# A change to a kernel

A Trainium2 kernel in Tile. Each change is traced through the code before it is run; then its result is given, and at the end why.

## The inputs

From the reference program:

~~~python
D_MODEL = 1024
BATCH = 1
SEQ = 1024
DEPTH = 1
DEC_BATCH = 1
DEC_SEQ = 1024
PAST_LEN = 128
N_MEM = 256
DA_HEADS = 4
DA_DH = D_MODEL // 16
DA_DV = 2 * DA_DH
DA_W = DA_HEADS * DA_DV
CV_W = D_MODEL // 4
CONV_K = 3
MX_HEADS = 4
MX_DH = D_MODEL // 16
MX_W = MX_HEADS * MX_DH
MIX_W = DA_W + CV_W + MX_W
QK_W = 2 * DA_HEADS * DA_DH
SPLITS = (QK_W, QK_W, DA_W, DA_W, CV_W, CV_W, CV_W, CV_W, MX_W, MX_W)
IN_W = sum(SPLITS)
ROPE_THETA = 500000.0
ROT_DIM = DA_DH // 4
Q_BLOCK = 128
ALPHA = (2 * DEPTH) ** 0.25
BETA = (8 * DEPTH) ** -0.25
LN_EPS = 1e-5
kernel_name = "hybrid_diffattn_shortconv_memxattn_encoder"
_first_inputs = setup_inputs
_narrow_inputs = setup_inputs
~~~

The reference program's inputs, by name, type and shape:

~~~text
x_prompt: float32 [1, 1024, 1024]
x_sample: float32 [1, 1024, 1024]
mem_prompt: float32 [1, 256, 1024]
mem_sample: float32 [1, 256, 1024]
in_ln_g: float32 [1024]
in_ln_b: float32 [1024]
w_in: float32 [1, 1024, 3584]
w_mem_kv: float32 [1, 1024, 512]
lam_q1: float32 [1, 64]
lam_k1: float32 [1, 64]
lam_q2: float32 [1, 64]
lam_k2: float32 [1, 64]
subln_g: float32 [1, 128]
conv_w: float32 [1, 3, 256]
w_o: float32 [1, 1024, 1024]
ln_g: float32 [1, 1024]
ln_b: float32 [1, 1024]
~~~

## The kernel

This version passes the check below.

~~~python
import heapq
import math
from contextlib import ExitStack
import numpy as np
import concourse.bass as bass
import concourse.tile as tile
from concourse import mybir
from concourse.masks import make_identity
from concourse._compat import with_exitstack
F32 = mybir.dt.float32
F32R = mybir.dt.float32r
AF = mybir.ActivationFunctionType
ALU = mybir.AluOpType
AX = mybir.AxisListType
PSUM = bass.MemoryType.PSUM
DRAM = bass.MemoryType.DRAM
P = 128
D = 1024
S = 1024
HS = 512
KB = D // P
H = 4
DH = 64
NMEM = 256
ROT = 16
THETA = 500000.0
ALPHA = 2.0 ** 0.25
EPS = 1e-5
LAM_INIT = 0.8 - 0.6 * math.exp(0.0)
QSCALE = DH ** -0.5
Q0, K0, V0, G0 = 0, 512, 1024, 1536
CB, CC, CH, CG = 2048, 2304, 2560, 2816
QM, GM = 3072, 3328
MKV = 3584
SETS = (("A", 1), ("B", 1), ("N", 6), ("V", 4), ("G", 4), ("CB", 2), ("CC", 2), ("CH", 2), ("CG", 2),
        ("QM", 2), ("GM", 2), ("MK", 2), ("MV", 2))
TILE = {}
for _n, _c in SETS:
    for _j in range(_c):
        TILE[_n, _j] = len(TILE)
NT = len(TILE)
def column_order():
    hc = np.arange(8)[:, None] * DH
    tiles = []
    for off in (0, ROT // 2):
        x = (hc + off + np.arange(ROT // 2)[None, :]).reshape(-1)
        tiles.append(np.concatenate([Q0 + x, K0 + x]))
    rest = (hc + ROT + np.arange(DH - ROT)[None, :]).reshape(-1)
    tiles.extend(np.concatenate([Q0 + rest, K0 + rest]).reshape(6, P))
    for base, n in ((V0, 4), (G0, 4), (CB, 2), (CC, 2), (CH, 2), (CG, 2), (QM, 2), (GM, 2), (MKV, 4)):
        for j in range(n):
            tiles.append(base + j * P + np.arange(P))
    return np.concatenate(tiles)
def rope_tables():
    inv = (np.float32(THETA) ** (-np.arange(0, ROT, 2, dtype=np.float32) / np.float32(ROT))).astype(np.float32)
    ang = np.arange(S, dtype=np.float32)[:, None] * inv[None, :]
    out = np.zeros((2, P, 2, HS), np.float32)
    for i, f in enumerate((np.cos, np.sin)):
        t = f(ang).astype(np.float32).T
        full = np.tile(t, (16, 1))
        full[:64] *= np.float32(QSCALE)
        out[0, :, i] = full[:, :HS]
        out[1, :, i] = full[:, HS:]
    return out
class Flow:
    def __init__(self):
        self.t, self.n, self.due = 0.0, 0, []
    def pe(self, ns):
        self.t += ns
        while self.due and self.due[0][0] <= self.t:
            heapq.heappop(self.due)[2]()
    def after(self, ns, fn):
        done = []
        def once():
            if not done:
                done.append(True)
                fn()
        self.n += 1
        heapq.heappush(self.due, (self.t + ns, self.n, once))
        return once
    def flush(self):
        while self.due:
            self.t = max(self.t, self.due[0][0])
            heapq.heappop(self.due)[2]()
@with_exitstack
def encoder(ctx, tc, x0, x1, xt1, memt, wt, wo, cols, lam4, rope, ln_rows, y0, y1):
    nc = tc.nc
    X, Y = (x0, x1), (y0, y1)
    fl = Flow()
    after = fl.after
    ctx.enter_context(tc.manual_schedule())
    pool = ctx.enter_context(tc.tile_pool(name="sb", bufs=1))
    dram = ctx.enter_context(tc.tile_pool(name="dr", bufs=1, space=DRAM))
    psS = ctx.enter_context(tc.tile_pool(name="psS", bufs=2, space=PSUM))
    psF = ctx.enter_context(tc.tile_pool(name="psF", bufs=1, space=PSUM))
    psT = ctx.enter_context(tc.tile_pool(name="psT", bufs=1, space=PSUM))
    psO = ctx.enter_context(tc.tile_pool(name="psO", bufs=1, space=PSUM))
    BUFS = dict(wraw=2, wh=2, wl=2, raw=2, kst=3, qraw=2, qd=3, vh=2, vl=2, e0=8, e1=2, th=2, tl=2,
                ev=4, gt=2, og=2, sq=1, rb=1, xt=2, cu=1, cy=1, small=16)
    def sb(shape, dt, tag, name):
        return pool.tile(shape, dt, tag=tag, name=name, bufs=BUFS.get(tag, 1))
    dma = nc.sync.dma_start
    V, G, A, T = nc.vector, nc.gpsimd, nc.scalar, nc.tensor
    def hi_of(out, x, scale=1.0):
        G.tensor_scalar(out, x, scale, 1.0, op0=ALU.mult, op1=ALU.mult)
    def lo_of(out, x, hi, eng=None):
        (eng or V).tensor_tensor(out, x, hi.bitcast(F32), op=ALU.subtract)
    def flat(t, offset, ap):
        return bass.AP(tensor=t.tensor, offset=t.offset + offset, ap=ap)
    const = {}
    def constants():
        ident = const["ident"] = pool.tile([P, P], F32, name="ident")
        make_identity(nc, ident)
        ones = const["ones"] = pool.tile([P, 1], F32, name="ones")
        G.memset(ones, 1.0)
        mhalf = const["mhalf"] = pool.tile([P, 8], F32, name="mhalf")
        G.memset(mhalf, -0.5)
        ccol = const["ccol"] = pool.tile([P, 32], F32, name="ccol")
        dma(ccol, cols)
        lamt = const["lamt"] = sb([P, 4, DH], F32, "rb", "lamt")
        dma(lamt, flat(lam4, 0, [[0, P], [DH, 4], [1, DH]]))
    def small_constants():
        ccol, lamt = const["ccol"], const["lamt"]
        gain = const["gain"] = pool.tile([P, 1], F32, name="gain")
        V.tensor_scalar(gain, ccol[:, 22:23], 0.5 * (1.0 - LAM_INIT), None, op0=ALU.mult)
        cwh = const["cwh"] = pool.tile([P, 2, 3], F32, name="cwh")
        V.tensor_scalar(cwh, ccol[:, 16:22].rearrange("p (j k) -> p j k", j=2), 0.5, None, op0=ALU.mult)
        lpr = sb([P, 2, DH], F32, "sq", "lpr")
        V.tensor_tensor(lpr[:, 0], lamt[:, 0], lamt[:, 1], op=ALU.mult)
        V.tensor_tensor(lpr[:, 1], lamt[:, 2], lamt[:, 3], op=ALU.mult)
        ls = pool.tile([P, 2], F32, name="ls")
        V.reduce_sum(ls, lpr, axis=AX.X)
        le = pool.tile([P, 2], F32, name="le")
        A.activation(le, ls, AF.Exp)
        lam = const["lam"] = pool.tile([P, 1], F32, name="lam")
        V.tensor_scalar(lam, le[:, 0:1], le[:, 1:2], LAM_INIT, op0=ALU.subtract, op1=ALU.add)
    def dt_(shape, name):
        return dram.tile(shape, F32, name=name)
    qk_d = [dt_([16, DH, S], f"qk{g}") for g in range(2)]
    g_d = [dt_([H, P, S], f"gate{g}") for g in range(2)]
    qm_d = [dt_([2, P, S], f"qm{g}") for g in range(2)]
    gm_d = [dt_([2, P, S], f"gm{g}") for g in range(2)]
    km_d = dt_([2, P, 2 * NMEM], "km")
    vm_d = dt_([4, P, NMEM], "vm")
    mix_d = [[dt_([KB, P, HS], f"mix{g}_{i}") for i in range(2)] for g in range(2)]
    st_d = dt_([2, S], "st")
    stats = [pool.tile([P, 8, 2], F32, name=f"st{g}") for g in range(2)]
    hT = {}
    def new_hT(half):
        for k in range(KB):
            for n in "hl":
                hT[n, k, half] = sb([P, HS], F32R, f"{n}{k}_{half}", f"hT{n}{k}_{half}")
    def row_stats(g, t, xt):
        st = stats[g]
        bs = sb([P, 2, 6], F32, "small", "bs")
        for j in range(2):
            V.bn_stats(bs[:, j, :], xt[:, j * HS:(j + 1) * HS])
        mv = sb([P, 2], F32, "small", "mv")
        V.bn_aggr(mv, bs)
        ve = sb([P, 1], F32, "small", "ve")
        G.tensor_scalar(ve, mv[:, 1:2], 1.0, EPS, op0=ALU.mult, op1=ALU.add)
        G.tensor_tensor(st[:, t, 1:2], ve, const["mhalf"][:, 0:1], op=ALU.pow)
        G.tensor_scalar(st[:, t, 0:1], mv[:, 0:1], -1.0, 1.0, op0=ALU.mult, op1=ALU.mult)
    xs = []
    def load_x(t):
        xs.append(sb([P, D], F32, ("kst", "kst", "kst", "qd", "qd", "qd", "e1", "e1")[t], "x"))
        dma(xs[t], X[0][t * P:(t + 1) * P, :])
    def norm_tile(t):
        st = stats[0]
        V.tensor_scalar(xs[t], xs[t], st[:, t, 0:1], st[:, t, 1:2], op0=ALU.add, op1=ALU.mult)
    def norm_transpose(half, kb):
        gcol, bcol = const["ccol"][:, 0:8], const["ccol"][:, 8:16]
        pt = psT.tile([P, HS], F32, tag="t", name="pt")
        for i in range(4):
            T.transpose(pt[:, i * P:(i + 1) * P], xs[4 * half + i][:, kb * P:(kb + 1) * P], const["ident"])
        hf = sb([P, HS], F32, "xt", "hf")
        A.activation(hf, pt, AF.Identity, bias=bcol[:, kb:kb + 1], scale=gcol[:, kb:kb + 1])
        hi_of(hT["h", kb, half], hf)
        lo_of(hT["l", kb, half], hf, hT["h", kb, half])
        fl.pe(440)
    def stats_step(t):
        x = sb([P, D], F32, "cu" if t % 2 else "cy", "xs")
        dma(x, X[1][t * P:(t + 1) * P, :])
        def run():
            row_stats(1, t, x)
            if t == 7:
                for i in range(2):
                    after(2000, lambda i=i: dma(flat(st_d, i * S, [[1, P], [P, 8]]), stats[1][:, :, i]))
        after(5000, run)
    def second_norm(half, gap):
        gcol, bcol = const["ccol"][:, 0:8], const["ccol"][:, 8:16]
        rows = sb([P, 2, HS], F32, "cu" if half else "cy", "strow")
        dma(rows, flat(st_d, half * HS, [[0, P], [S, 2], [1, HS]]))
        new_hT(half)
        c = slice(half * HS, half * HS + HS)
        def step(kb):
            x = sb([P, HS], F32, "xt", "xt")
            dma(x, xt1[kb * P:(kb + 1) * P, c])
            hi, lo = hT["h", kb, half], hT["l", kb, half]
            after(2300, lambda: V.tensor_tensor(x, x, rows[:, 0], op=ALU.add))
            after(3000, lambda: G.tensor_tensor(x, x, rows[:, 1], op=ALU.mult))
            after(4100, lambda: A.activation(x, x, AF.Identity, bias=bcol[:, kb:kb + 1], scale=gcol[:, kb:kb + 1]))
            after(4800, lambda: hi_of(hi, x))
            after(5400, lambda: lo_of(lo, x, hi))
        for kb in range(KB):
            after(kb * gap, lambda kb=kb: step(kb))
    raws, split = {}, {}
    def weights_load(key):
        if key not in raws:
            raw = sb([P, D], F32, "wraw", "wraw")
            dma(raw, wt[TILE[key]])
            raws[key] = raw
    def weights_split(key):
        if key not in split:
            weights_load(key)
            raw = raws.pop(key)
            wh = sb([P, D], F32R, "wh", "wh")
            wl = sb([P, D], F32R, "wl", "wl")
            hi_of(wh, raw)
            lo_of(wl, raw, wh, G)
            split[key] = wh, wl
    class Fillers:
        def __init__(self, items):
            self.items = items
            self.i = self.k = self.bank = 0
            self.tiles = [(it[0], it[1]) if it[0] not in ("do", "out") else None for it in items]
        def done(self):
            return self.i >= len(self.items)
        def ahead(self, i):
            out = []
            for key in self.tiles[i:]:
                if key is not None and (not out or out[-1] != key):
                    out.append(key)
                if len(out) == 3:
                    break
            return out
        def step(self):
            while not self.done() and self.items[self.i][0] == "do":
                self.items[self.i][1]()
                self.i += 1
            if self.done():
                return False
            name, j, g, half = self.items[self.i]
            if name == "out":
                outs[8 * g + j].passes(half, self.k)
                self.k += 1
                if self.k == KB:
                    self.i += 1
                    self.k = 0
                return True
            key = (name, j)
            if self.k == 0:
                keys = self.ahead(self.i)
                for old in [o for o in split if o not in keys[:2]]:
                    del split[old]
                weights_split(key)
                self.keys = keys
                self.ps = self.next_bank(f"p{name}")
            wh, wl = split[key]
            kb, ps = self.k, self.ps
            k = slice(kb * P, (kb + 1) * P)
            if name in ("MK", "MV"):
                hh, hl = memh[kb][:, 0], memh[kb][:, 1]
            else:
                hh, hl = hT["h", kb, half], hT["l", kb, half]
            T.matmul(ps, wh[:, k], hh, start=kb == 0, stop=False)
            T.matmul(ps, wh[:, k], hl, start=False, stop=False)
            T.matmul(ps, wl[:, k], hh, start=False, stop=kb == KB - 1)
            self.k += 1
            if self.k == 1:
                if len(self.keys) > 1:
                    weights_split(self.keys[1])
                if len(self.keys) > 2:
                    weights_load(self.keys[2])
            if self.k == KB:
                self.i += 1
                self.k = 0
                EVAC[name](ps, j, g, half)
            fl.pe(650)
            return True
        def next_bank(self, name):
            self.bank ^= 1
            return psF.tile([P, HS], F32, tag=f"f{self.bank}", name=name)
        def side_bank(self, shape, name):
            return psF.tile(shape, F32, tag=f"f{self.bank ^ 1}", name=name)
        def left(self):
            return sum(KB for it in self.items[self.i:] if it[0] != "do") - self.k
    def store(dst, src, ns=1500):
        after(ns, lambda: dma(dst, src))
    rot = {}
    def evac_a(ps, j, g, half):
        cs = sb([P, 2, HS], F32, "raw", "cs")
        dma(cs, rope[half])
        t = [sb([P, HS], F32, "ev", f"rt{i}") for i in range(2)]
        V.tensor_tensor(t[0], ps, cs[:, 0], op=ALU.mult)
        V.tensor_tensor(t[1], ps, cs[:, 1], op=ALU.mult)
        rot["a"] = cs, t
    def evac_b(ps, j, g, half):
        cs, t = rot["a"]
        u = [sb([P, HS], F32, "ev", f"ru{i}") for i in range(2)]
        V.tensor_tensor(u[0], ps, cs[:, 1], op=ALU.mult)
        V.tensor_tensor(u[1], ps, cs[:, 0], op=ALU.mult)
        def join():
            G.tensor_tensor(t[0], t[0], u[0], op=ALU.subtract)
            G.tensor_tensor(t[1], u[1], t[1], op=ALU.add)
            for i in range(2):
                store(qk_d[g][:, 48 + 8 * i:56 + 8 * i, half * HS:half * HS + HS], t[i], 2500)
        after(1500, join)
    def evac_n(ps, j, g, half):
        s = sb([P, HS], F32, "ev", "qks")
        A.activation(s, ps, AF.Copy, scale=QSCALE if j < 3 else 1.0)
        r, i = 0, j // 3
        while r < P:
            n, o = divmod((j % 3) * P + r, 48)
            cnt = min(48 - o, P - r)
            store(qk_d[g][8 * i + n, o:o + cnt, half * HS:half * HS + HS], s[r:r + cnt, :])
            r += cnt
    vhl = {}
    def evac_v(ps, j, g, half):
        s = sb([P, HS], F32, "ev", "vs")
        A.activation(s, ps, AF.Copy)
        if half == 0:
            vhl[g, j] = (sb([P, 8, P], F32R, "vh", "vh"), sb([P, 8, P], F32R, "vl", "vl"))
        vh, vl = (t[:, 4 * half:4 * half + 4, :] for t in vhl[g, j])
        def turn():
            pt = fillers.side_bank([P, 4, P], "pvt")
            for i in range(4):
                T.transpose(pt[:, i, :], s[:, i * P:(i + 1) * P], const["ident"])
            A.activation(vh, pt, AF.Copy)
            lo_of(vl, pt, vh)
            fl.pe(440)
        extra.append((fl.t + 2000, turn))
    def silu2(out, ps):
        th = sb([P, HS], F32, "ev", "tanh")
        A.activation(th, ps, AF.Tanh, scale=0.5)
        V.scalar_tensor_tensor(out, th, 1.0, ps, op0=ALU.add, op1=ALU.mult)
    def evac_gate(dst):
        def go(ps, j, g, half):
            s = sb([P, HS], F32, "ev", "gs")
            silu2(s, ps)
            store(dst[g][j, :, half * HS:half * HS + HS], s, 2500)
        return go
    def evac_qm(ps, j, g, half):
        s = sb([P, HS], F32, "ev", "qms")
        A.activation(s, ps, AF.Copy, scale=QSCALE)
        store(qm_d[g][j, :, half * HS:half * HS + HS], s)
    cv = {}
    def evac_cc(ps, j, g, half):
        s = sb([P, HS], F32, "ev", "ccs")
        A.activation(s, ps, AF.Copy)
        cv["c", half] = s
    def evac_ch(ps, j, g, half):
        if half == 0:
            cv["u"] = sb([P, S + 2], F32, "cu", "u")
            G.memset(cv["u"][:, 0:1], 0.0)
            G.memset(cv["u"][:, S + 1:S + 2], 0.0)
        u = cv["u"]
        V.tensor_tensor(u[:, 1 + half * HS:1 + half * HS + HS], ps, cv["c", half], op=ALU.mult)
        if half == 1:
            y = cv["y"] = sb([P, S], F32, "cy", "yc")
            cwh = const["cwh"]
            G.tensor_scalar(y, u[:, 0:S], cwh[:, j, 0:1], 1.0, op0=ALU.mult, op1=ALU.mult)
            V.scalar_tensor_tensor(y, u[:, 1:S + 1], cwh[:, j, 1:2], y, op0=ALU.mult, op1=ALU.add)
            V.scalar_tensor_tensor(y, u[:, 2:S + 2], cwh[:, j, 2:3], y, op0=ALU.mult, op1=ALU.add)
    def evac_cb(ps, j, g, half):
        y = cv["y"][:, half * HS:half * HS + HS]
        V.tensor_tensor(y, ps, y, op=ALU.mult)
    def evac_cg(ps, j, g, half):
        s2 = sb([P, HS], F32, "ev", "s2")
        silu2(s2, ps)
        y = cv["y"]
        def join():
            G.tensor_tensor(s2, s2, y[:, half * HS:half * HS + HS], op=ALU.mult)
            store(mix_d[g][half][4 + j], s2, 2000)
        after(2000, join)
    memh = []
    def load_mem(kb):
        raw = sb([P, HS], F32, ("th", "tl", "og", "gt")[kb % 4], "mraw")
        dma(raw, memt[kb])
        memh.append([sb([P, 2, HS], F32R, "e0", "memh"), raw])
    def split_mem(kb):
        t, raw = memh[kb]
        A.activation(t[:, 0], raw, AF.Copy)
        lo_of(t[:, 1], raw, t[:, 0])
        memh[kb] = t
    def evac_mk(ps, j, g, half):
        s = sb([P, HS], F32, "ev", "mks")
        A.activation(s, ps, AF.Copy)
        store(km_d[j], s)
    def evac_mv(ps, j, g, half):
        s = sb([P, HS], F32, "ev", "mvs")
        A.activation(s, ps, AF.Copy)
        def turn():
            pt = fillers.side_bank([P, 4, P], "pmt")
            for i in range(4):
                T.transpose(pt[:, i, :], s[:, i * P:(i + 1) * P], const["ident"])
            o = sb([P, 4, P], F32, "ev", "mvo")
            A.activation(o, pt, AF.Copy)
            fl.pe(440)
            store(vm_d.rearrange("t p c -> p t c")[:, :, j * P:(j + 1) * P], o)
        extra.append((fl.t + 2000, turn))
    EVAC = dict(A=evac_a, B=evac_b, N=evac_n, V=evac_v, G=evac_gate(g_d), CB=evac_cb, CC=evac_cc, CH=evac_ch,
                CG=evac_cg, QM=evac_qm, GM=evac_gate(gm_d), MK=evac_mk, MV=evac_mv)
    extra = []
    def run_extra(force=False):
        while extra and (force or 4 <= fillers.k):
            due = min(extra, key=lambda x: x[0])
            if not force and due[0] > fl.t:
                return
            extra.remove(due)
            due[1]()
    class Job:
        def __init__(self, g, h, half):
            self.g, self.h, self.half = g, h, half
            self.mem = h is None
            self.tiles, self.qd, self.k, self.late = [], {}, None, []
        def load_keys(self):
            g, h = self.g, self.h
            if self.mem:
                self.kraw = sb([P, 4, NMEM], F32, "raw", "kmraw")
                for i in range(2):
                    dma(self.kraw[i * DH:(i + 1) * DH],
                        flat(km_d, g * NMEM, [[2 * NMEM, DH], [DH * 2 * NMEM, 4], [1, NMEM]]))
                self.vraw = sb([P, 2, NMEM], F32, "raw", "vmraw")
                dma(self.vraw, vm_d[2 * g:2 * g + 2].rearrange("t p c -> p t c"))
            else:
                self.kraw = []
                for c in range(2):
                    raw = sb([P, S], F32, "raw", "kraw")
                    dma(raw, flat(qk_d[g], (8 + 2 * h + c) * DH * S, [[0, 2], [S, DH], [1, S]]))
                    self.kraw.append(raw)
        def split_keys(self, c):
            if self.mem:
                if c == 0:
                    ks = sb([P, 4, NMEM], F32R, "kst", "kmst")
                    hi_of(ks, self.kraw)
                    lo_of(ks[64:128], self.kraw[64:128], ks[64:128])
                    self.k = [ks]
                else:
                    v = sb([P, 8, 2, DH], F32R, "kst", "vmst")
                    raw = self.vraw.rearrange("p t (h d) -> p (t h) d", d=DH)
                    hi_of(v[:, :, 0, :], raw)
                    lo_of(v[:, :, 1, :], raw, v[:, :, 0, :])
                    self.k.append(v)
            else:
                if c == 0:
                    self.k = []
                ks = sb([P, S], F32R, "kst", "kst")
                hi_of(ks, self.kraw[c])
                lo_of(ks[64:128, :], self.kraw[c][64:128, :], ks[64:128, :])
                self.k.append(ks)
        def load_q(self, i):
            if self.mem:
                raw = sb([P, 4, P], F32, "qraw", "qmraw")
                for r in range(2):
                    dma(raw[r * DH:(r + 1) * DH],
                        flat(qm_d[self.g], self.half * HS + i * P, [[S, DH], [DH * S, 4], [1, P]]))
            else:
                raw = sb([P, HS], F32, "qraw", "qraw")
                dma(raw, flat(qk_d[self.g], (2 * self.h + i) * DH * S + self.half * HS, [[0, 2], [S, DH], [1, HS]]))
            self.qd[i] = raw
        def split_q(self, i):
            raw = self.qd[i]
            qd = sb([P, 2] + list(raw.shape[1:]), F32R, "qd", "qd")
            hi_of(qd[:, 0], raw)
            lo_of(qd[:, 1], raw, qd[:, 0])
            self.qd[i] = qd
        def load_gates(self):
            self.gt = []
            for p in range(2 if self.mem else 1):
                gt = sb([P, HS], F32, "gt", "gt")
                src = gm_d[self.g][p] if self.mem else g_d[self.g][self.h]
                dma(gt, src[:, self.half * HS:self.half * HS + HS])
                self.gt.append(gt)
        def score(self, qt, c):
            ps = psS.tile([P, S], F32, tag="s", name="ps")
            if self.mem:
                for h in range(H):
                    for t in range(2):
                        T.matmul(ps[:, h * NMEM:(h + 1) * NMEM], self.qd[qt][:, t, h, :], self.k[0][:, h, :],
                                 start=t == 0, stop=t == 1)
                mx = sb([P, 4], F32, "small", "mxm")
                V.tensor_reduce(mx, ps.rearrange("p (h m) -> p h m", h=4), AX.X, ALU.max, negate=True)
                e = sb([P, S], F32, "e0", "em")
                sm = sb([P, 4], F32, "small", "smm")
                for h in range(H):
                    s = slice(h * NMEM, (h + 1) * NMEM)
                    A.activation(e[:, s], ps[:, s], AF.Exp, bias=mx[:, h:h + 1], accum_out=sm[:, h:h + 1])
                r = sb([P, 4], F32, "small", "rm")
                def norm():
                    V.reciprocal(r, sm)
                    for h in range(H):
                        s = slice(h * NMEM, (h + 1) * NMEM)
                        G.tensor_scalar(e[:, s], e[:, s], r[:, h:h + 1], 1.0, op0=ALU.mult, op1=ALU.mult)
                self.late.append(after(2500, norm))
                self.tiles.append(e)
                fl.pe(900)
                return
            if c == 0:
                self.sm = sb([P, 2], F32, "small", "sm")
                self.mx = sb([P, 2], F32, "small", "mx")
                self.e = []
            for j in range(2):
                for t in range(2):
                    T.matmul(ps[:, j * HS:j * HS + HS], self.qd[c][:, t, qt * P:(qt + 1) * P],
                             self.k[c][:, j * HS:j * HS + HS], start=t == 0, stop=t == 1)
            mx, sm = self.mx, self.sm
            V.tensor_reduce(mx[:, c:c + 1], ps, AX.X, ALU.max, negate=True)
            ec = sb([P, S], F32, f"e{c}", f"e{c}")
            A.activation(ec, ps, AF.Exp, bias=mx[:, c:c + 1], accum_out=sm[:, c:c + 1])
            self.e.append(ec)
            if c == 1:
                e = self.e
                r = sb([P, 2], F32, "small", "r")
                def scale():
                    V.reciprocal(r, sm)
                    G.tensor_scalar(e[1], e[1], r[:, 1:2], const["lam"], op0=ALU.mult, op1=ALU.mult)
                    self.late.append(after(1000, lambda: V.scalar_tensor_tensor(
                        e[0], e[0], r[:, 0:1], e[1], op0=ALU.mult, op1=ALU.subtract)))
                self.late.append(after(2500, scale))
                self.tiles.append(e[0])
            fl.pe(860)
        def turn(self, u):
            while self.late:
                self.late.pop(0)()
            pt = psT.tile([P, HS], F32, tag="t", name="pt")
            for i in range(4):
                T.transpose(pt[:, i * P:(i + 1) * P], self.tiles[i][:, u * P:(u + 1) * P], const["ident"])
            th = sb([P, HS], F32R, "th", "th")
            A.activation(th, pt, AF.Copy)
            tl = sb([P, HS], F32R, "tl", "tl")
            lo_of(tl, pt, th)
            self.t = th, tl
            fl.pe(440)
        def av(self, u):
            th, tl = self.t
            if self.mem:
                h, kb = u // 2, u % 2
                if kb == 0:
                    self.po = psO.tile([P, HS], F32, tag="o", name="po")
                v = self.k[1][:, kb * 4 + h].rearrange("p s d -> p (s d)")
                T.matmul(self.po, v, th, start=kb == 0, stop=False)
                T.matmul(self.po, v, tl, start=False, stop=kb == 1)
                if kb == 1:
                    self.end_mem(h)
                fl.pe(432)
            else:
                if u == 0:
                    self.po = psO.tile([P, HS], F32, tag="o", name="po")
                vh, vl = vhl[self.g, self.h]
                T.matmul(self.po, vh[:, u, :], th, start=u == 0, stop=False)
                T.matmul(self.po, vl[:, u, :], th, start=False, stop=False)
                T.matmul(self.po, vh[:, u, :], tl, start=False, stop=u == 7)
                fl.pe(648)
                if u == 7:
                    self.end_head()
        def end_mem(self, h):
            po, p, r0 = self.po, h // 2, (h % 2) * DH
            bot = sb([DH, HS], F32, "sq", "bot")
            A.activation(bot, po[DH:P, :], AF.Copy)
            if h % 2 == 0:
                self.og = sb([P, HS], F32, "og", "ogm")
            og = self.og
            V.tensor_tensor(og[r0:r0 + DH, :], po[0:DH, :], bot, op=ALU.add)
            if h % 2 == 1:
                gt = self.gt[p]
                V.scalar_tensor_tensor(og, og, 0.5, gt, op0=ALU.mult, op1=ALU.mult)
                store(mix_d[self.g][self.half][6 + p], og)
        def end_head(self):
            po = self.po
            self.sq = sb([P, HS], F32, "sq", "sq")
            A.activation(self.sq, po, AF.Square)
            self.og = sb([P, HS], F32, "og", "og")
            V.scalar_tensor_tensor(self.og, po, const["gain"], self.gt[0], op0=ALU.mult, op1=ALU.mult)
            extra.append((fl.t + 4000, self.rms))
        def rms(self):
            pr = fillers.side_bank([P, 4], "pr")
            for i in range(4):
                T.matmul(pr[:, i:i + 1], self.sq[:, i * P:(i + 1) * P], const["ones"], start=True, stop=True)
            ms = sb([P, 4], F32, "small", "ms")
            V.tensor_scalar(ms, pr, 1.0 / P, EPS, op0=ALU.mult, op1=ALU.add)
            rs = sb([P, 4], F32, "small", "rs")
            G.tensor_tensor(rs, ms, const["mhalf"][:, 0:4], op=ALU.pow)
            g, h, half, og = self.g, self.h, self.half, self.og
            rd = dram.tile([4, P], F32, name=f"rd{g}_{h}_{half}")
            rb = sb([P, HS], F32, "rb", "rb")
            def back():
                dma(rd.rearrange("i p -> p i"), rs)
                dma(rb, flat(rd, 0, [[0, P], [1, HS]]))
            after(1500, back)
            def fin():
                G.tensor_tensor(og, og, rb, op=ALU.mult)
                store(mix_d[g][half][h], og)
            after(8000, fin)
            fl.pe(100)
    def job_steps(job, before, nxt):
        prev, prev2 = before
        out = []
        def add(*fns):
            out.append([f for f in fns if f])
        def pf(fn, *a):
            return lambda: fn(*a)
        def av(j, u):
            return pf(j.av, u) if j else None
        def tu(u):
            return pf(prev.turn, u) if prev else None
        new_head = nxt and not (nxt.g == job.g and nxt.h == job.h)
        for s in range(4):
            if job.mem:
                sc = [[pf(job.score, s, 0)], []]
                if s < 3:
                    sc[1].append(pf(job.split_q, s + 1))
                    if s < 2:
                        sc[1].append(pf(job.load_q, s + 2))
            else:
                sc = [[pf(job.score, s, c)] for c in range(2)]
            if s == 1:
                if prev:
                    sc[0].append(prev.load_gates)
                if nxt and new_head:
                    sc[0].append(nxt.load_keys)
            if s == 2 and nxt:
                sc[1].append(pf(nxt.load_q, 0))
                sc[1].append(pf(nxt.load_q, 1))
                if new_head:
                    sc[1].append(pf(nxt.split_keys, 0))
            if s == 3 and nxt:
                sc[0].append(pf(nxt.split_q, 0))
                if new_head:
                    sc[1].append(pf(nxt.split_keys, 1))
                else:
                    sc[1].append(lambda: setattr(nxt, "k", job.k))
                if not nxt.mem:
                    sc[1].append(pf(nxt.split_q, 1))
            add(*sc[0])
            if s == 0:
                add(av(prev2, 7), tu(0))
            else:
                add(av(prev, 2 * s - 1), tu(2 * s))
            add(*sc[1])
            add(av(prev, 2 * s), tu(2 * s + 1))
        return [x for x in out if x]
    def run(steps, until):
        total = fillers.left() - sum(KB for it in fillers.items[until:] if it[0] != "do")
        done = 0
        for n, step in enumerate(steps):
            for fn in step:
                fn()
            while done < total * (n + 1) // len(steps):
                fillers.step()
                done += 1
                run_extra()
        run_extra(True)
    W = {}
    def load_wo(n, gap):
        def step(kb):
            raw = sb([P, HS], F32, "ev", "woraw")
            dma(raw, wo[kb * P:(kb + 1) * P, n * HS:(n + 1) * HS])
            wh = sb([P, HS], F32R, f"h{kb}_{n}", f"woh{kb}_{n}")
            wl = sb([P, HS], F32R, f"l{kb}_{n}", f"wol{kb}_{n}")
            W[kb, n] = wh, wl
            def split():
                hi_of(wh, raw)
                lo_of(wl, raw, wh)
            after(2500, split)
        for kb in range(KB):
            after(kb * gap, lambda kb=kb: step(kb))
    W["rows"] = []
    def load_rows():
        i = len(W["rows"])
        for tag in ("wh", "wl"):
            r = sb([P, D], F32, tag, f"lnrow{i}")
            dma(r, flat(ln_rows, len(W["rows"]) * D, [[0, P], [1, D]]))
            W["rows"].append(r)
    class Out:
        def __init__(self, g, t):
            self.g, self.t = g, t
        def load(self):
            g, t = self.g, self.t
            self.mr = sb([P, KB, P], F32, "wraw", "mraw")
            dma(self.mr, mix_d[g][t // 4].rearrange("k p c -> p k c")[:, :, (t % 4) * P:(t % 4 + 1) * P])
            self.xt = sb([P, D], F32, ("raw", "raw", "cu", "cy", "kst", "kst", "e0", "e0")[t] if g == 0 else "e0", "xr")
            dma(self.xt, X[g][t * P:(t + 1) * P, :])
        def prepare(self):
            tags = ("e1", "e1") if self.t % 2 else ("vh", "vl")
            self.mh = sb([P, KB, P], F32R, tags[0], "mixh")
            hi_of(self.mh, self.mr)
            self.ml = sb([P, KB, P], F32R, tags[1], "mixl")
            lo_of(self.ml, self.mr, self.mh)
        def residual(self):
            xt, st = self.xt, stats[self.g]
            ag, ab = W["rows"][0:2]
            G.tensor_scalar(xt, xt, st[:, self.t, 0:1], st[:, self.t, 1:2], op0=ALU.add, op1=ALU.mult)
            after(1000, lambda: V.tensor_tensor(xt, xt, ag, op=ALU.mult))
            after(2000, lambda: G.tensor_tensor(xt, xt, ab, op=ALU.add))
        def passes(self, n, kb):
            if kb == 0:
                self.ps = fillers.next_bank("pout")
            wh, wl = W[kb, n]
            for ti, (a, b) in enumerate(((self.mh, wh), (self.mh, wl), (self.ml, wh))):
                T.matmul(self.ps, a[:, kb, :], b, start=kb == 0 and ti == 0, stop=kb == KB - 1 and ti == 2)
            if kb == KB - 1:
                c = slice(n * HS, n * HS + HS)
                V.tensor_tensor(self.xt[:, c], self.ps, self.xt[:, c], op=ALU.add)
                if n == 0:
                    self.bs = sb([P, 2, 6], F32, "small", "bso")
                V.bn_stats(self.bs[:, n, :], self.xt[:, c])
                if n == 1:
                    self.finish()
            fl.pe(650)
        def finish(self):
            lg, lb = W["rows"][2:4]
            mv = sb([P, 2], F32, "small", "mvo")
            V.bn_aggr(mv, self.bs)
            ve = sb([P, 1], F32, "small", "veo")
            G.tensor_scalar(ve, mv[:, 1:2], 1.0, EPS, op0=ALU.mult, op1=ALU.add)
            G.tensor_tensor(ve, ve, const["mhalf"][:, 0:1], op=ALU.pow)
            y = self.xt
            for n in range(2):
                c = slice(n * HS, n * HS + HS)
                V.scalar_tensor_tensor(y[:, c], self.xt[:, c], mv[:, 0:1], lg[:, c], op0=ALU.subtract, op1=ALU.mult)
            for n in range(2):
                c = slice(n * HS, n * HS + HS)
                V.scalar_tensor_tensor(y[:, c], y[:, c], ve, lb[:, c], op0=ALU.mult, op1=ALU.add)
                A.dma_start(Y[self.g][self.t * P:(self.t + 1) * P, c], y[:, c])
    def items(g, names, halves):
        return [(n.rstrip("0123456789"), int(n.lstrip("ABCGHKMNQV") or 0), g, half)
                for n in names.split() for half in halves]
    first = "A B N0 N3 V0"
    last = "QM0 QM1 GM0 GM1 G3"
    both = (0, 1)
    plan = [
        [(0, "N1 N4", both)], [(0, "V1 N2 N5", both)], [(0, "G1 CC0 CH0", both)], [(0, "V2 CB0 CG0", both)],
        [(0, "G2 CC1 CH1", both)], [(0, "V3 CB1 CG1", both)], [(0, last, (0,))], [(0, last, (1,))],
        [(1, first, (0,)), (1, first, (1,))], [(1, "G0 N1", both)],
        [(1, "N4 N2", both)], [(1, "V1 N5", both)], [(1, "G1 CC0 CH0", both)], [(1, "V2 CB0", both)],
        [(1, "CG0 G2", both)], [(1, "V3 CC1 CH1", both)], [(1, "QM0 QM1 G3", both)],
        [(1, "GM0 GM1 CB1 CG1", (0,))], [(1, "GM0 GM1 CB1 CG1", (1,))],
    ]
    its = [("MK", 0, 0, 0), ("MK", 1, 0, 0), ("MV", 0, 0, 0), ("MV", 1, 0, 0)]
    its += items(0, first, (0,)) + items(0, first + " G0", (1,)) + items(0, "G0", (0,))
    n_first = len(its)
    until = []
    for group in plan:
        for g, names, halves in group:
            its += items(g, names, halves)
        until.append(len(its))
    outs = [Out(g, t) for g in range(2) for t in range(8)]
    def start_out():
        load_rows()
        outs[0].load()
        outs[1].load()
        after(3000, lambda: [G.tensor_scalar(r, r, ALPHA, 1.0, op0=ALU.mult, op1=ALU.mult) for r in W["rows"][:2]])
        after(3500, outs[0].prepare)
        after(4500, outs[0].residual)
    def ahead(t, what):
        return ("do", lambda: [getattr(outs[t], w)() for w in what.split()])
    n_last = len(its) - 1
    its[n_last:] = [("do", start_out), its[n_last], ("do", load_rows), ("do", outs[1].prepare),
                     ("do", lambda: load_wo(1, 900))]
    its += [("out", 0, 0, 0), ahead(1, "residual"), ("out", 1, 0, 0)]
    until[-1] = len(its)
    its += [ahead(2, "load"), ("out", 0, 0, 1), ahead(3, "load"), ("out", 1, 0, 1), ahead(2, "prepare residual")]
    for t in range(2, 16):
        its += [("out", t % 8, t // 8, 0)]
        if t < 15:
            its += [ahead(t + 1, "prepare residual")]
        if t < 14:
            its += [ahead(t + 2, "load")]
        its += [("out", t % 8, t // 8, 1)]
        if t == 3:
            until.append(len(its))
    fillers = Fillers(its)
    early = []
    jobs = [Job(g, h, half) for g in range(2) for h in (0, 1, 2, 3, None) for half in range(2)]
    weights_load(("MK", 0))
    for kb in range(KB):
        load_mem(kb)
    weights_load(("MK", 1))
    constants()
    for t in range(4):
        load_x(t)
    weights_split(("MK", 0))
    for kb in range(KB):
        split_mem(kb)
    weights_split(("MK", 1))
    new_hT(0)
    new_hT(1)
    for t in range(4):
        row_stats(0, t, xs[t])
        if t:
            norm_tile(t - 1)
    norm_tile(3)
    small_constants()
    for t in range(4):
        after(2500 + 1500 * t, lambda t=t: load_x(4 + t))
    for kb in range(KB):
        early.append((12500 + 900 * kb, lambda kb=kb: norm_transpose(0, kb)))
    for t in range(4):
        after(20000 + 1500 * t, lambda t=t: row_stats(0, 4 + t, xs[4 + t]))
        after(21700 + 1500 * t, lambda t=t: norm_tile(4 + t))
    for kb in range(KB):
        early.append((32000 + 1800 * kb, lambda kb=kb: norm_transpose(1, kb)))
    while fillers.i < n_first:
        fillers.step()
        run_extra()
        while early and early[0][0] <= fl.t:
            early.pop(0)[1]()
        if fillers.k == 4 and fillers.i == n_first - 3:
            jobs[0].load_keys()
            jobs[0].load_q(0)
            jobs[0].load_q(1)
        if fillers.k == 6 and fillers.i == n_first - 2:
            for c in range(2):
                jobs[0].split_keys(c)
                jobs[0].split_q(c)
    before = [None, None]
    for n, job in enumerate(jobs):
        if n < 2:
            for i in range(4):
                after(1000 + 8000 * i, lambda t=4 * n + i: stats_step(t))
        if n in (7, 8):
            second_norm(n - 7, 3300)
        if n == 18:
            load_wo(0, 1500)
        run(job_steps(job, before, jobs[n + 1] if n + 1 < len(jobs) else None), until[n])
        before = [job, before[0]]
    last_job = jobs[-1]
    last_job.load_gates()
    last_job.turn(0)
    for u in range(8):
        for k in range(5):
            fillers.step()
        if u == 0:
            before[1].av(7)
        last_job.av(u)
        if u < 7:
            last_job.turn(u + 1)
    while not fillers.done():
        fillers.step()
    fl.flush()
def kernel(x_prompt, x_sample, mem_prompt, mem_sample, in_ln_g, in_ln_b, w_in, w_mem_kv,
           lam_q1, lam_k1, lam_q2, lam_k2, subln_g, conv_w, w_o, ln_g, ln_b):
    import concourse.bacc as bacc
    from concourse.bass_utils import run_bass_kernel_spmd
    def a(v):
        return np.asarray(v)
    w = np.concatenate([a(w_in)[0], a(w_mem_kv)[0]], axis=1)
    wt = w[:, column_order()].reshape(KB, P, NT, P).transpose(2, 1, 0, 3).reshape(NT, P, KB * P)
    memt = np.concatenate([a(mem_prompt)[0].T, a(mem_sample)[0].T], axis=1).reshape(KB, P, 2 * NMEM)
    cols = np.zeros((P, 32), np.float32)
    cols[:, 0:8] = a(in_ln_g).reshape(KB, P).T
    cols[:, 8:16] = a(in_ln_b).reshape(KB, P).T
    cols[:, 16:22] = a(conv_w)[0].reshape(3, 2, P).transpose(2, 1, 0).reshape(P, 6)
    cols[:, 22] = a(subln_g)[0]
    lam4 = np.concatenate([a(lam_q1), a(lam_k1), a(lam_q2), a(lam_k2)], axis=0)
    ln_rows = np.stack([a(in_ln_g), a(in_ln_b), a(ln_g).reshape(-1), a(ln_b).reshape(-1)])
    arrays = {
        "x0": a(x_prompt)[0], "x1": a(x_sample)[0], "xt1": a(x_sample)[0].T, "memt": memt, "wt": wt,
        "wo": a(w_o)[0], "cols": cols, "lam4": lam4, "rope": rope_tables(), "ln_rows": ln_rows,
    }
    arrays = {f"in_{n}": np.ascontiguousarray(v) for n, v in arrays.items()}
    nc = bacc.Bacc("TRN2", target_bir_lowering=False, num_devices=1, dynamic_dma_scratch_size=1024)
    args = [nc.dram_tensor(n, v.shape, mybir.dt.from_np(v.dtype), kind="ExternalInput").ap() for n, v in arrays.items()]
    args += [nc.dram_tensor(f"out_{i}", (S, D), F32, kind="ExternalOutput").ap() for i in range(2)]
    with tile.TileContext(nc) as tc:
        encoder(tc, *args)
    r = run_bass_kernel_spmd(nc, [arrays], core_ids=[0])
    return tuple(r.results[0][f"out_{i}"].reshape(1, S, D) for i in range(2))
~~~

## The check

Each version is built for the chip and then run in the instruction-level simulator with its race detector on. The run must end, and the outputs must be finite and agree with the reference within bounds. A version can fail by a data race, a semaphore race, a deadlock, NaN or inf, wrong values, a read of memory that it has not written, or a refusal by the build. The simulator fills memory that was never written with NaN and refuses most reads of bytes that still belong to an earlier tile. Tile gives a tile its slot at its first write; tiles of one tag take their slots in the order in which the code first writes them, while other ready work may be reordered; a deadlock over slots is found when the kernel is built.

## Change 1, to the kernel above

~~~diff
--- before.py
+++ after.py
@@ -32,6 +32,7 @@
 CB, CC, CH, CG = 2048, 2304, 2560, 2816
 QM, GM = 3072, 3328
 MKV = 3584
+LAG = 2200
 SETS = (("A", 1), ("B", 1), ("N", 6), ("V", 4), ("G", 4), ("CB", 2), ("CC", 2), ("CH", 2), ("CG", 2),
         ("QM", 2), ("GM", 2), ("MK", 2), ("MV", 2))
 TILE = {}
@@ -198,7 +199,7 @@
             dma(x, xt1[kb * P:(kb + 1) * P, c])
             hi, lo = hT["h", kb, half], hT["l", kb, half]
             after(2300, lambda: V.tensor_tensor(x, x, rows[:, 0], op=ALU.add))
-            after(3000, lambda: G.tensor_tensor(x, x, rows[:, 1], op=ALU.mult))
+            after(3000, lambda: V.tensor_tensor(x, x, rows[:, 1], op=ALU.mult))
             after(4100, lambda: A.activation(x, x, AF.Identity, bias=bcol[:, kb:kb + 1], scale=gcol[:, kb:kb + 1]))
             after(4800, lambda: hi_of(hi, x))
             after(5400, lambda: lo_of(lo, x, hi))
@@ -210,14 +211,17 @@
             raw = sb([P, D], F32, "wraw", "wraw")
             dma(raw, wt[TILE[key]])
             raws[key] = raw
-    def weights_split(key):
+    def weights_split(key, eng=None):
         if key not in split:
             weights_load(key)
             raw = raws.pop(key)
             wh = sb([P, D], F32R, "wh", "wh")
             wl = sb([P, D], F32R, "wl", "wl")
             hi_of(wh, raw)
-            lo_of(wl, raw, wh, G)
+            if eng is V:
+                after(1500, lambda: lo_of(wl, raw, wh, V))
+            else:
+                lo_of(wl, raw, wh, G)
             split[key] = wh, wl
     class Fillers:
         def __init__(self, items):
@@ -269,7 +273,7 @@
             self.k += 1
             if self.k == 1:
                 if len(self.keys) > 1:
-                    weights_split(self.keys[1])
+                    weights_split(self.keys[1], None if self.tiles[self.i] == self.tiles[self.i - 1] or self.i < n_first else V)
                 if len(self.keys) > 2:
                     weights_load(self.keys[2])
             if self.k == KB:
@@ -413,7 +417,7 @@
         def __init__(self, g, h, half):
             self.g, self.h, self.half = g, h, half
             self.mem = h is None
-            self.tiles, self.qd, self.k, self.late = [], {}, None, []
+            self.tiles, self.qd, self.k, self.late, self.fresh = [], {}, None, [], []
         def load_keys(self):
             g, h = self.g, self.h
             if self.mem:
@@ -434,20 +438,22 @@
                 if c == 0:
                     ks = sb([P, 4, NMEM], F32R, "kst", "kmst")
                     hi_of(ks, self.kraw)
-                    lo_of(ks[64:128], self.kraw[64:128], ks[64:128])
+                    raw = self.kraw
+                    self.fresh.append(after(LAG, lambda: lo_of(ks[64:128], raw[64:128], ks[64:128])))
                     self.k = [ks]
                 else:
                     v = sb([P, 8, 2, DH], F32R, "kst", "vmst")
                     raw = self.vraw.rearrange("p t (h d) -> p (t h) d", d=DH)
                     hi_of(v[:, :, 0, :], raw)
-                    lo_of(v[:, :, 1, :], raw, v[:, :, 0, :])
+                    self.late.append(after(LAG, lambda: lo_of(v[:, :, 1, :], raw, v[:, :, 0, :])))
                     self.k.append(v)
             else:
                 if c == 0:
                     self.k = []
                 ks = sb([P, S], F32R, "kst", "kst")
-                hi_of(ks, self.kraw[c])
-                lo_of(ks[64:128, :], self.kraw[c][64:128, :], ks[64:128, :])
+                raw = self.kraw[c]
+                hi_of(ks, raw)
+                self.fresh.append(after(LAG, lambda: lo_of(ks[64:128, :], raw[64:128, :], ks[64:128, :])))
                 self.k.append(ks)
         def load_q(self, i):
             if self.mem:
@@ -463,7 +469,7 @@
             raw = self.qd[i]
             qd = sb([P, 2] + list(raw.shape[1:]), F32R, "qd", "qd")
             hi_of(qd[:, 0], raw)
-            lo_of(qd[:, 1], raw, qd[:, 0])
+            self.fresh.append(after(LAG, lambda: lo_of(qd[:, 1], raw, qd[:, 0])))
             self.qd[i] = qd
         def load_gates(self):
             self.gt = []
@@ -474,6 +480,8 @@
                 self.gt.append(gt)
         def score(self, qt, c):
             ps = psS.tile([P, S], F32, tag="s", name="ps")
+            while self.fresh:
+                self.fresh.pop(0)()
             if self.mem:
                 for h in range(H):
                     for t in range(2):
@@ -661,7 +669,7 @@
             W[kb, n] = wh, wl
             def split():
                 hi_of(wh, raw)
-                lo_of(wl, raw, wh)
+                after(1200, lambda: lo_of(wl, raw, wh))
             after(2500, split)
         for kb in range(KB):
             after(kb * gap, lambda kb=kb: step(kb))
@@ -686,7 +694,7 @@
             self.mh = sb([P, KB, P], F32R, tags[0], "mixh")
             hi_of(self.mh, self.mr)
             self.ml = sb([P, KB, P], F32R, tags[1], "mixl")
-            lo_of(self.ml, self.mr, self.mh)
+            after(1500, lambda: lo_of(self.ml, self.mr, self.mh))
         def residual(self):
             xt, st = self.xt, stats[self.g]
             ag, ab = W["rows"][0:2]
~~~

### Trace

1. Hunks in diff order:
- `LAG = 2200`: a constant only.
- `second_norm`: the multiply by `rows[:, 1]` moves from G to V. It touches tag `xt` and the `cu`/`cy` rows.
- `weights_split(key, eng=None)`: with V, the low half of `wl` is issued 1500 later. Tags `wraw`, `wh`, `wl`.
- `Fillers.step`: chooses V when the current tile differs from the previous one and `self.i >= n_first`.
- `Job.__init__`: adds the list `fresh`.
- `split_keys`: the low halves are delayed by LAG, into `fresh` or `late`. Tags `raw`, `kst`.
- `split_q`: the low half is delayed into `fresh`. Tags `qraw`, `qd`.
- `score`: empties `fresh` before its matmuls.
- `load_wo`: the low half is delayed by a further 1200. Tags `ev`, `l{kb}_{n}`.
- `Out.prepare`: the low half `self.ml` is delayed by 1500. Tags `wraw`, `vl`/`e1`.

2. `second_norm`. `x` and `rows[:, 1]` are both SBUF F32 of [P, 512], so V may multiply them in place as it does the add before it. Both operands start at partition 0, so the two-input quadrant hazard in the Trainium skill's VectorE page does not arise. The timers run 2300, 3000, 4100 in code order. This closes.

3. `Flow`. `after(ns, fn)` pushes `fn` with time `self.t + ns`; nothing is traced until `pe` moves `self.t` past that time, or until the returned `once` is called. A delayed write therefore enters the program only then, after every instruction issued meanwhile. For each delayed low half the question is whether a reader is issued first. Dependencies follow the order in which the code issues accesses, so a reader issued first gets no wait on the later write.

4. `weights_split` with V. The call stands at `self.k == 1`, before that step's `fl.pe(650)`. With time 0 at the call, the next steps end at 650, 1300 and 1950, so the 1500 timer fires by the end of the third. The key is `keys[1]`, whose first matmul comes no sooner than the next item, seven more steps after this one. `wl` is written first. `raw` has left `raws`, but the closure holds it; `wraw` has two slots, and `weights_load(self.keys[2])` takes the one of the current tile's raw, already split. The index test `self.tiles[self.i - 1]` is in range. This closes.

5. `split_q` and `split_keys`. Each closure takes local `qd`, `ks`, `raw`, new in each call, so no late binding goes astray. The readers are the matmuls in `score`, and `while self.fresh: self.fresh.pop(0)()` stands before them. `once` has a `done` list, so timer and flush cannot both run the body; a second run of the in-place `ks[64:128]` subtraction would have been wrong. `split_q(s + 1)` for a memory job follows `score(s)` and precedes `score(s + 1)`, which flushes. `split_q(c)` of `jobs[0]` is flushed by its first score.

6. `vmst` goes to `late`. Its reader is `av` of the memory job, run after `turn`, which empties `late`. The `turn` that produces `self.t` for the first `av` stands before it, so the low half is issued. The `raw` slots held longer: after the split in job 7, `evac_a` needs `raw` in job 8 only after eight filler steps, 5200, beyond LAG 2200. This closes.

7. `load_wo`. For `load_wo(1, 900)`, the last block starts at 6300, is split at about 8800, and its low half falls due at about 10000, plus rounding to steps. The first reads of `W[kb, 1]` come in `("out", 0, 0, 1)`, after two output items of eight passes, 10400 in all, and block 7 is read seven passes later. For `load_wo(0, 1500)` the start is at the head of job 18, with four projection items of 5200 before `out`. The low halves come first.

8. `Out.prepare`, tile 0. `start_out` sets `prepare` at 3500, then one projection item of eight steps runs. On filler time alone the timer fires at 3900, so the low half would be due at 5400 against 5200. However, job 18's `score`, `turn` and `av` also call `fl.pe`, and its 16 steps share 48 filler passes, so eight passes cross at least two steps and add several hundred or more. The margin appears to hold, though thin.

9. `Out.prepare`, tile 1. `("do", outs[1].prepare)` stands before `("out", 0, 0, 0)`, eight passes of 650 before `("out", 1, 0, 0)`. It closes. In the loop, `ahead(t + 1, "prepare residual")` is followed by `("out", t % 8, t // 8, 1)`, again eight passes, 5200 against 1500. A middle trip, t = 8: tile 9 is prepared before tile 8's second half, so it closes. The last prepare, tile 15, is the same.

10. Tile 2 remains, prepared outside the loop: `its += [ahead(2, "load"), ("out", 0, 0, 1), ahead(3, "load"), ("out", 1, 0, 1), ahead(2, "prepare residual")]`, and then the loop opens with `its += [("out", t % 8, t // 8, 0)]` for t = 2. Does any pass lie between this prepare and tile 2's first pass? None does.

11. Run by hand: the step that ends tile 1's second half raises `self.i` and returns. The next `step()` enters `while not self.done() and self.items[self.i][0] == "do"`, runs `prepare` and `residual` of tile 2, and continues in the same call to `outs[8 * g + j].passes(half, self.k)` with k = 0. With time T at the prepare, the low half is due at T + 1500. `passes(0, 0)` issues `(self.ml, wh)`, a matmul reading `self.ml[:, 0, :]`, before its `fl.pe(650)`. No `pe` lies between, so no timer can fire.

12. On filler time the passes for kb = 0, 1 and 2 start at T, T + 650 and T + 1300, and `lo_of(self.ml, ...)` is issued at the end of the third. Job steps between could shorten this to fewer passes, but kb = 0 always reads first. `self.ml` is a fresh tile under tag `vl`, since `self.t % 2` is 0, with no earlier write under that name. Nothing like the flush in `score` exists here.

13. Weighing: step 11's read is issued before any write of the tile on every schedule, since it rests on the order of issue alone. The tile has no written contents, and possibly no slot, when the matmul reads it; bytes in a `vl` slot would belong to earlier `vl` tiles or be unwritten. The thin margin in step 8 is only secondary. The forecast is a refused read of memory that this tile has not written, at output tile 2's first pass.

Verdict before the run: it reads memory that it has not written, or goes out of bounds (chance of passing: 4 in 100).

### Result

The version deadlocked.

~~~text
DeadlockException: Deadlock detected!
Tile pr_8573 (needed by I-8574, InstMatmult from kernel.py::587) is waiting for a slot of tag 'f1' of pool 'psF' (bufs=1); all of that tag's slots are held by pGM_8437.
Tile gs_8517 (needed by I-8520, InstTensorScalarPtr from kernel.py::340) is waiting for a slot of tag 'ev' of pool 'sb' (bufs=4); all of that tag's slots are held by tanh_8518, woraw_8466, woraw_8489, woraw_8510.
If the tiles on a line above must be live at the same time, raise bufs= for their tag or give some of them another tag.
  line 874, in kernel: with tile.TileContext(nc) as tc:
~~~

## Trying a fix

The last line holds the fault: `gs_8517`, the output of `silu2`, finds all four `ev` slots taken by `tanh_8518` and three `woraw` tiles. `pGM_8437` cannot be released before that V write reads it, so `pr_8573` waits on `f1`. In job 18 `load_wo(0, 1500)` loads a block every 1500; the change's `after(1200, ...)` extends each block's life from 2500 to 3700, so three overlap instead of two. Their freeing `lo_of` stands on V behind the blocked write. The repair tried here keeps two blocks at most: a wider gap does so and keeps the lag, and job 18 has time. Separately, step 11's tile 2 read remains; `passes` must issue the pending low half first, as `score` does.

~~~diff
--- before.py
+++ after.py
@@ -695,5 +695,5 @@
             hi_of(self.mh, self.mr)
             self.ml = sb([P, KB, P], F32R, tags[1], "mixl")
-            after(1500, lambda: lo_of(self.ml, self.mr, self.mh))
+            self.low = after(1500, lambda: lo_of(self.ml, self.mr, self.mh))
         def residual(self):
             xt, st = self.xt, stats[self.g]
@@ -704,4 +704,5 @@
         def passes(self, n, kb):
             if kb == 0:
+                self.low()
                 self.ps = fillers.next_bank("pout")
             wh, wl = W[kb, n]
@@ -831,5 +832,5 @@
             second_norm(n - 7, 3300)
         if n == 18:
-            load_wo(0, 1500)
+            load_wo(0, 2800)
         run(job_steps(job, before, jobs[n + 1] if n + 1 < len(jobs) else None), until[n])
         before = [job, before[0]]
~~~

Even with each timer late by a 900 step, a low half is due within 5500 of its block's nominal start, before the block two later at 5600. Two `woraw`, `tanh` and `gs` fit four slots. The last block's low half comes by about 26000, before the first output pass near 28900. `once` makes the forced call safe. The remaining risk is `load_wo(1, 900)`, whose longer lives beside `s2` can hold up the sync queue. Chance of passing: 83 in 100.

The patched version passed the check.

The run confirms the two repairs together, in the simulator and not on a chip. No run tested the hunk for `self.low` alone. The patch cures both faults: the wider gap removes the slot cycle, and `self.low()` puts the write before the read. It gives up earlier loading of the first half of `wo` and, for tile 2, the lag of the low half. `load_wo(1, 900)` keeps its short gap, with raws that now live longer; it passed as it stands. The limit of two blocks holds only for four `ev` slots shared with `tanh` and `gs`; the message's remedy of a larger `bufs` was not tried.

## Why change 1 failed

The deciding rule: a new tile's first write needs a slot that has been freed, and under `tc.manual_schedule()`, where each engine issues its instructions in the order written, a release issued later on the same engine cannot free it for a write that waits ahead of it. Before the change the nominal life of 2500 was shorter than two gaps of 1500, so `tanh` and `gs` found two slots beside the raws.

For the second fault the rule is step 3's: a read issued before the write gets no wait on it. The old `lo_of` directly in `prepare` put the write first.

On a chip. The build stops while the instructions are being ordered, so no program exists and nothing reaches a chip.

The trace in hindsight. What step 7 states about order holds, but it left out the deciding question. It asked only whether the low halves precede the readers of `W[kb, n]`, and never counted the slots of `raw = sb([P, HS], F32, "ev", "woraw")`, although step 4 did count slots for `wraw` and step 6 looked at how long `raw` slots are held. A later last read was treated as costing no slot.

Steps 10 to 12 hold: they name a second fault that does stand in the failing code. The build stopped on the slots, so no run showed that fault. Step 13 is the false step: it forecast that read as the failure, because the slot question had not been asked of `ev`.

To carry over. When a change delays a tile's last read, recount how many tiles of its tag are live (lifetime over load spacing, plus other users of the tag), and check whether the freeing read is queued behind a write that needs a slot.
